# A change to a kernel

A Trainium2 kernel in raw Bass. Each change is traced through the code before it is run; then its result is given, and at the end why.

## The inputs

From the reference program:

~~~python
D_MODEL = 1024
BATCH = 1
SEQ = 1024
DEPTH = 1
SB_HEAD_DIM = 64
SB_WIDTH = D_MODEL // 4
SB_HEADS = SB_WIDTH // SB_HEAD_DIM
SB_BLOCK = 128
DN_HEAD_DIM = 128
DN_WIDTH = D_MODEL // 2
DN_HEADS = DN_WIDTH // DN_HEAD_DIM
DN_CONV = 4
DN_CHUNK = 64
HG_VAL_DIM = 64
HG_KEY_DIM = 64
HG_WIDTH = D_MODEL // 4
HG_HEADS = HG_WIDTH // HG_VAL_DIM
HG_KEY_WIDTH = HG_HEADS * HG_KEY_DIM
HG_CHUNK = 16
D_MIX = SB_WIDTH + DN_WIDTH + HG_WIDTH
SPLIT_SIZES = (SB_WIDTH, SB_WIDTH, SB_WIDTH,
               3 * DN_WIDTH, DN_WIDTH, DN_HEADS, DN_HEADS,
               HG_KEY_WIDTH, HG_KEY_WIDTH, HG_WIDTH, HG_WIDTH)
D_IN_PROJ = sum(SPLIT_SIZES)
D_FF = -(-8 * D_MODEL // (3 * 256)) * 256
EPS = 1e-6
kernel_name = "hybrid_sb_gdn_hgrn2_trunk"
_drawn_inputs = setup_inputs
def setup_inputs(seed: int = 0) -> dict:
    key = jax.random.key(seed)
    ks = jax.random.split(key, 20)
    f32 = jnp.float32
    def gain(k, shape):
        return 1.0 + 0.02 * jax.random.normal(k, shape, f32)
    dt = jnp.exp(jax.random.uniform(ks[6], (DEPTH, DN_HEADS), f32, math.log(1e-3), math.log(1e-1)))
    return {
        "x": jax.random.normal(ks[0], (BATCH, SEQ, D_MODEL), f32),
        "norm1": gain(ks[1], (DEPTH, D_MODEL)),
        "w_in": jax.random.normal(ks[2], (DEPTH, D_MODEL, D_IN_PROJ), f32) * D_MODEL ** -0.5,
        "sb_gain": gain(ks[3], (DEPTH, SB_HEAD_DIM)),
        "dn_conv": jax.random.normal(ks[4], (DEPTH, DN_CONV, 3 * DN_WIDTH), f32) * DN_CONV ** -0.5,
        "dn_a_log": jnp.log(jax.random.uniform(ks[5], (DEPTH, DN_HEADS), f32, 1.0, 16.0)),
        "dn_dt_bias": dt + jnp.log(-jnp.expm1(-dt)),
        "dn_gain": gain(ks[7], (DEPTH, DN_HEAD_DIM)),
        "hg_lb_logits": 0.1 * jax.random.normal(ks[8], (DEPTH, HG_KEY_WIDTH), f32),
        "hg_gain": gain(ks[9], (DEPTH, HG_VAL_DIM)),
        "w_out": jax.random.normal(ks[10], (DEPTH, D_MIX, D_MODEL), f32) * D_MIX ** -0.5,
        "norm2": gain(ks[11], (DEPTH, D_MODEL)),
        "w_gate": jax.random.normal(ks[12], (DEPTH, D_MODEL, D_FF), f32) * D_MODEL ** -0.5,
        "w_up": jax.random.normal(ks[13], (DEPTH, D_MODEL, D_FF), f32) * D_MODEL ** -0.5,
        "w_down": jax.random.normal(ks[14], (DEPTH, D_FF, D_MODEL), f32) * D_FF ** -0.5,
        "final_norm": gain(ks[15], (D_MODEL,)),
    }
def setup_inputs(seed=0):
    import zlib
    import numpy as np
    out = dict(_drawn_inputs(seed))
    spreads = {}
    factors = {'norm1': 3.024,
     'sb_gain': 5.097,
     'dn_gain': 7.365,
     'hg_gain': 8.0,
     'norm2': 4.456,
     'final_norm': 2.861}
    for name, (base, spread) in spreads.items():
        noise = np.random.default_rng([zlib.crc32(name.encode()), seed]).standard_normal(out[name].shape)
        drawn = base * np.exp(spread * noise) if base else spread * noise
        out[name] = __import__('jax').numpy.asarray(drawn.astype(out[name].dtype))
    for name, factor in factors.items():
        out[name] = (out[name] * factor).astype(out[name].dtype)
    return out
~~~

## The kernel

This version passes the check below. Parts that the changes do not touch are left out, as marked.

~~~python
import concourse.bass as bass
from concourse import mybir
from contextlib import ExitStack
F32 = mybir.dt.float32
F32R = mybir.dt.float32r
BF16 = mybir.dt.bfloat16
I32 = mybir.dt.int32
ALU = mybir.AluOpType
ACT = mybir.ActivationFunctionType
AX = mybir.AxisListType
ds = bass.ds
P = 128
HALF = 512
EPS = 1e-6
LEVELS = 7
def trunk_program(nc, a, out):
    T, D = a["x"].shape[1:]
    F = a["w_gate"].shape[2]
    NT, KT, NF = T // P, D // P, F // P
    SBH = 4
    SBD = a["sb_gain"].shape[1]
    DNH = a["dn_a_log"].shape[1]
    HGD = a["hg_gain"].shape[1]
    SBW, DNW, HGW = SBH * SBD, DNH * P, D // 4
    NC = 3 * DNW // P
    C_DN = 3 * SBW
    C_Z = C_DN + 3 * DNW
    C_AB = C_Z + DNW
    C_HQ = C_AB + 2 * DNH
    C_HF, C_HI, C_HG = C_HQ + HGW, C_HQ + 2 * HGW, C_HQ + 3 * HGW
    def tile_of(kind, j, first, per_pass, at):
        return kind, first + j * P, per_pass * P, at + j * P
# ... lines 33 to 44 stand in the diff
    TM = SB_AT + SBW
    UNITS = []
    for hp in range(2):
        for q in range(NT):
            for at in range(0, (q + 1) * P, HALF):
# ... lines 50 to 66 stand in the diff
    ntok, nend = before(TOKM, NH), before(ENDS, NH)
    tm_dram = nc.dram_tensor("projected_tm", [T, TM], F32, kind="Internal").ap()
    cm_dram = nc.dram_tensor("projected_cm", [HK_AT + 2, P, T], F32, kind="Internal").ap()
    gc_dram = nc.dram_tensor("decay_rows", [NT * DNH, P], F32, kind="Internal").ap()
    w_in = a["w_in"][0].rearrange("(k p) n -> p k n", p=P)
# ... lines 72 to 77 left out
    with ExitStack() as ctx:
        sems = {}
# ... lines 80 to 83 left out
        act_h = sb("act_h", [P, KT, T], F32R)
        act_l = sb("act_l", [P, KT, T], F32R)
# ... lines 86 to 89 left out
        ff_h = sb("ff_h", [P, 2, T], F32R)
        ff_l = sb("ff_l", [P, 2, T], F32R)
        w_raw = sb("w_raw", [P, 2, KT, P])
        ident = sb("ident", [P, P])
# ... lines 94 to 124 left out
            def carve(*shape):
                n = 1
                for s in shape:
                    n *= s
                v = area[:, at[0]:at[0] + n]
                at[0] += n
                assert at[0] <= AREA, (at[0] / 256)
                if len(shape) == 2:
                    v = v.rearrange("p (a b) -> p a b", b=shape[1])
                if len(shape) == 3:
                    v = v.rearrange("p (a b c) -> p a b c", b=shape[1], c=shape[2])
                return v
            return carve, used
        carve, used = carver()
# ... lines 139 to 142 left out
        carve, used = carver()
# ... lines 144 to 150 left out
        raw_2 = carve(2 * KT, P).rearrange("p (f k) c -> p f k c", f=2)
# ... lines 152 to 155 left out
        T1 = (act_h[:, 0:4, HALF:], act_l[:, 0:4, HALF:], ff_wide[:, 2:4, :].rearrange("p f (k c) -> p (f k) c", c=HALF))
        lo_cols, hi_cols = slice(0, HALF), slice(HALF, T)
        def quarters(v):
            return v.rearrange("p a k c -> p (a k c)").rearrange("p (q c) -> p q c", c=HALF)
        def rows_of(v):
# ... lines 161 to 166 stand in the diff
        last_h, last_l = (v.rearrange("p k c -> p (k c)").rearrange("p (f c) -> p f c", c=T) for v in T2[0:2])
        final_row = gs[:, 0:2, :].rearrange("p a b -> p (a b)")
        last_junk = raw_2[:, 0, 0:4, :].rearrange("p k c -> p (k c)")
        carve, used = carver()
        sb_t = carve(6, T)
        v_tm = carve(NT, SBW)
        raw = carve(2, T + 3)
# ... lines 174 to 176 left out
        cs = carve(2, HALF)
        cact = carve(2, HALF)
        tm_stage = carve(2, 4, P)
        ab_t = cv[:, :, :].rearrange("p a b -> p (a b)")
# ... lines 181 to 186 stand in the diff
        kT = carve(2 * DNH, P).rearrange("p (z h) c -> p z h c", z=2)
        xy, xy_last, tb0 = carve(DNH, 32), carve(DNH, 64), carve(DNH, 64)
        tb1 = carve(2 * DNH, 64).rearrange("p (z h) c -> p z h c", z=2)
        at = carve(2 * DNH, P).rearrange("p (z h) c -> p z h c", z=2)
# ... lines 191 to 204 left out
        gate = carve(DNW + HGW)
# ... lines 206 to 209 left out
        def bank(n):
            return banks[n // 2][:, n % 2, :]
        for name in ("consts", "gain_loaded", "small_loaded", "norm_ssq", "norm_ln", "norm_rstd", "norm_xn",
                     "norm_turned", "norm_h", "norm_l", "w_loaded0", "w_loaded1", "wh_ready", "wl_ready", "dense_done", "dense_evac",
                     "small_turned", "small_ready", "ab_low"):
# ... lines 215 to 221 stand in the diff
            sem(f"x_loaded{n}")
        for name in """rows_loaded gains_loaded o_stored0 o_stored1 gr_loaded pa_loaded pb_loaded kt_loaded0 kt_loaded1 qt_loaded hin_loaded0 hin_loaded1
# ... lines 224 to 229 left out
                raw_loaded0 raw_loaded1 use_done fh fl s_made silu ffv copied c11 c22 c21 t_raw t_high t_low_pool
                half_sum""".split():
            sem(name)
        def absolute_value(e, dst, src):
            return e.tensor_scalar(dst.bitcast(I32), src.bitcast(I32), 0x7fffffff, None, ALU.bitwise_and)
        block = ctx.enter_context(nc.Block())
        def reach(e, name, count):
            if not isinstance(count, int) or count > 0:
                e.wait_ge(sems[name], count)
        def load_tile(e, w, b, src):
            reach(e, "wl_ready", w - 1)
            e.dma_start(w_raw[:, b, :, 0:NAB] if w == W_AB else w_raw[:, b], src).then_inc(sems[f"w_loaded{b}"], 16)
# ... lines 242 to 248 stand in the diff
            e.wait_ge(sems["wh_ready"], w + 1)
            if w == W_AB:
                e.tensor_tensor(w_h[:, b, :, NAB:2 * NAB], w_raw[:, b, :, 0:NAB], w_h[:, b, :, 0:NAB].bitcast(F32), ALU.subtract).then_inc(sems["wl_ready"], 1)
                return
            e.tensor_tensor(w_l[:, b], w_raw[:, b], w_h[:, b].bitcast(F32), ALU.subtract).then_inc(sems["wl_ready"], 1)
        def dense_part(e, w, b, th, dst, first, last):
            if first == 0:
                e.wait_ge(sems["wl_ready"], w + 1)
            cols = slice(th * HALF, (th + 1) * HALF)
# ... lines 258 to 265 left out
            if last == KT:
                mm.then_inc(sems["dense_done"], 1)
        def dense_half(e, w, b, th, dst):
            dense_part(e, w, b, th, dst, 0, KT)
        def norm_stats(e, which, n):
# ... lines 271 to 275 left out
            dst, src = (junk_2, x_sb[:, n, :].rearrange("p (k c) -> p k c", c=P)) if which else (junk, x_sb[:, n, :])
            e.activation(dst, src, ACT.Square, accum_out=ssq[:, n:n + 1]).then_inc(sems["norm_ssq"], 1)
# ... lines 278 to 282 left out
        def norm_high(e, which, n):
            e.wait_ge(sems["norm_turned"], which * NT + n + 1)
            e.activation(act_h[:, :, n * P:(n + 1) * P], banks[n % 2][:, :, :].rearrange("p a (k c) -> p (a k) c", c=P),
                         ACT.Copy).then_inc(sems["norm_h"], 1)
# ... lines 287 to 304 left out
        def norm_low(e, which, n):
            e.wait_ge(sems["norm_h"], which * NT + n + 1)
            e.tensor_tensor(act_l[:, :, n * P:(n + 1) * P], banks[n % 2][:, :, :].rearrange("p a (k c) -> p (a k) c", c=P),
                            act_h[:, :, n * P:(n + 1) * P].bitcast(F32), ALU.subtract).then_inc(sems["norm_l"], 1)
# ... lines 309 to 408 left out
                e.wait_ge(sems["dense_done"], m + 1)
# ... lines 410 to 444 left out
        def decay_dve(e):
# ... lines 446 to 454 left out
            e.scalar_tensor_tensor(out=beta[:, :, :], in0=ab_tm[:, :, DNH:], scalar=0.0, in1=ab_s[:, :, DNH:],
                                        op0=ALU.min, op1=ALU.subtract).then_inc(sems["decay_dve"], 1)
# ... lines 457 to 465 left out
            e.tensor_tensor(rest[:, :, :], rest[:, :, :], gc[:, :, :], ALU.subtract).then_inc(sems["decay_dve"], 1)
# ... lines 467 to 487 left out
        def before_mixer_act(e):
            e.wait_ge(sems["q_sq"], before(IS_Q, NH))
# ... lines 490 to 497 left out
        def before_mixer_dve(e):
            e.wait_ge(sems["q_sq"], before(IS_Q, NH))
# ... lines 500 to 508 left out
        Z, AT, O, TURN = [bank(2), bank(3)], [bank(4), bank(5)], bank(6), bank(7)
        Ov = O[:, 0:2 * P].rearrange("p (u h d) -> p u h d", u=2, h=2)
# ... lines 511 to 527 stand in the diff
        def lead_tile(e, w):
            if w < W_OUT:
                load_tile(e, w, w % 2, mix_tile(w))
        def mix_free(e, k, th):
            last = k - 2 + th if k == NH else k - 2
            if last < 0:
                e.wait_ge(sems["dense_evac"], 2 * W_P1 - 1 + th)
            elif BY_DVE[last]:
                e.wait_ge(sems["act_ready"], before(GATED, last + 1))
# ... lines 537 to 542 stand in the diff
            hp, q, hh, at, n = UNITS[k]
            return hp * NT + q
        def load_early(e):
            e.wait_ge(sems["gc_stored"], 16)
            e.wait_ge(sems["act_stored0"], 16 * ((before(IS_Q, NH) + before(IS_K, NH)) // 2))
            e.wait_ge(sems["z_done"], NH // 2)
            e.dma_start(gr[:, :, :], gc_dram[0:DNH, :].partition_broadcast(P)).then_inc(sems["gr_loaded"], 16)
            e.dma_start(kT[:, 0], cm_dram[K_AT:K_AT + DNH, :, 0:P].rearrange("a p c -> p a c")).then_inc(sems["kt_loaded0"], 16)
            e.dma_start(qT[:, :, :], cm_dram[Q_AT:Q_AT + DNH, :, 0:P].rearrange("a p c -> p a c")).then_inc(sems["qt_loaded"], 16)
        def lead_sync(e):
            def store_act(k):
                at = (Q_AT if IS_Q[k] else K_AT - DNH) + CHANNEL[k]
                reach(e, "act_ready", before(GATED, k + 1))
# ... lines 556 to 565 stand in the diff
                    mix_taken(e, k - 1)
                    mix_taken(e, k)
# ... lines 568 to 578 stand in the diff
                reach(e, "o_evac", u + 1)
                e.dma_start(tm_dram[q * P:(q + 1) * P, SB_AT + hp * P:SB_AT + (hp + 1) * P],
# ... lines 581 to 587 stand in the diff
                    load_out(e, 0, 0)
                if 2 <= k < NH + 2 and (IS_Q[k - 2] or IS_K[k - 2]):
                    store_act(k - 2)
                if 2 <= k < NH + 2 and IS_F[k - 2]:
# ... lines 592 to 603 stand in the diff
            def scores(k):
                reach(e, "take_ready", k)
                for j in range(2):
                    hp, q, hh, at, n = UNITS[k + j]
                    rows = slice(hh * SBD, (hh + 1) * SBD)
                    first = (NT - 1 - q) * P + at
                    mm = e.matmul(Z[j][:, 0:n], sb_t[rows, hp, q * P:(q + 1) * P], sb_t[rows, 2 + hp, first:first + n],
# ... lines 611 to 622 left out
            def weigh(k):
# ... lines 624 to 628 left out
                for j in range(n // P):
                    m = NT - 1 - q + at // P + j
                    mm = e.matmul(Ov[:, u % 2, hh, :], wt[:, k % 2, j * P:(j + 1) * P],
                                  v_tm[:, m, hp * P + hh * SBD:hp * P + (hh + 1) * SBD],
# ... lines 633 to 655 stand in the diff
                    turn(k - 2)
                if 2 <= k < NH + 2:
                    weigh(k - 2)
        def mix_act(e):
            e.wait_ge(sems["k_zero"], 2)
            def forgotten(k):
                reach(e, f"hk_stored{k % 2}", 16 * sum(1 for n in range(k % 2, k, 2) if IS_F[n]))
            def take_dense(k):
                s, kind = k // 2, KINDS[k]
                e.wait_ge(sems["dense_done"], 2 * W_P1 + k + 1)
                if kind in ("swish", "swish_chan"):
                    reach(e, "act_ready", before(GATED, k - 1))
# ... lines 668 to 678 stand in the diff
                    ins = e.activation(cs[:, k % 2, :], bank(k % 2), ACT.Sigmoid, scale=-1.0)
                ins.then_inc(sems[f"mix_evac{k % 2}"], 1)
            def sticks(k):
# ... lines 682 to 684 left out
                e.activation(keep[:, k % 2, 0:n], Z[k % 2][:, 0:n], ACT.Sigmoid, scale=-SBD ** -0.5).then_inc(sems["keep_ready"], 1)
                reach(e, "a_ready", k - 1)
                e.activation(take[:, k % 2, 0:n], Z[k % 2][:, 0:n], ACT.Sigmoid, scale=SBD ** -0.5).then_inc(sems["take_ready"], 1)
            def weights(k):
# ... lines 689 to 691 left out
                e.activation(wt[:, k % 2, 0:n], AT[k % 2][:, 0:n], ACT.Copy).then_inc(sems["wt_ready"], 1)
            def conv_gate(k):
                reach(e, "conv_done", before(CONV, k + 1))
                reach(e, "act_ready", before(GATED, k - 1))
                forgotten(k)
                e.activation(cs[:, k % 2, :], cv[:, k % 2, :], ACT.Sigmoid).then_inc(sems["sg_ready"], 1)
            def query_squares(k):
                reach(e, "tm_turned", before(TURNED, k + 1))
                reach(e, "q_sq", before(IS_Q, k))
                for j in range(4):
                    ins = e.activation(junk_q[:, j, :], TURN[:, j * P:(j + 1) * P], ACT.Square,
# ... lines 703 to 709 stand in the diff
                    ins = e.activation(junk_q[:, j, :], tm_stage[:, k % 2, j, :], ACT.Square,
                                       accum_out=ssq_qk[:, 1, (k % 2) * 4 + j, CHANNEL[k] - DNH:CHANNEL[k] - DNH + 1])
                ins.then_inc(sems["k_sq"], 1)
            def out_squares(k):
# ... lines 714 to 717 left out
                for hh in range(2):
                    ins = e.activation(junk_o[:, hh, :], o_stage[:, u % 2, hh * SBD:(hh + 1) * SBD], ACT.Square,
                                       accum_out=ssq_sb[:, q, 2 * hp + hh:2 * hp + hh + 1])
                ins.then_inc(sems["o_sq"], 1)
            for k in range(NH + 5):
                if 1 <= k <= NH:
                    take_dense(k - 1)
                if 2 <= k < NH + 2:
# ... lines 726 to 733 stand in the diff
                    query_squares(k - 3)
                if 4 <= k < NH + 4 and IS_K[k - 4]:
                    key_squares(k - 4)
                if 4 <= k < NH + 4 and ENDS[k - 4]:
                    out_squares(k - 4)
# ... lines 739 to 745 stand in the diff
            e.wait_ge(sems["z_done"], NH // 2)
            e.wait_ge(sems["conv_done"], before(CONV, NH))
            e.wait_ge(sems["a_turned"], NH)
            e.wait_ge(sems["av_done"], NH)
        def mixed_to_dram(e):
            e.wait_ge(sems["cm_stored"], 16 * 4)
            for half in range(2):
                e.wait_ge(sems[f"tm_stored{half}"], 16 * (ntok // 2))
                e.wait_ge(sems[f"o_stored{half}"], 16 * (nend // 2))
                e.wait_ge(sems[f"act_stored{half}"], 16 * ((before(IS_Q, NH) + before(IS_K, NH)) // 2))
                e.wait_ge(sems[f"hk_stored{half}"], 16 * (before(IS_F, NH) // 2))
            e.wait_ge(sems["gc_stored"], 16)
            e.wait_ge(sems["q_sq"], before(IS_Q, NH))
# ... lines 759 to 761 left out
        def mix_pool(e):
            def left_after(k):
                hp, q, hh, at, n = UNITS[k]
                reach(e, "left_ready", k + 1)
                reach(e, "take_ready", k + 1)
# ... lines 767 to 774 stand in the diff
            def stick_left(k):
# ... lines 776 to 782 left out
            def convolve(k):
# ... lines 784 to 789 left out
                reach(e, "act_ready", before(GATED, k - 1))
                e.tensor_scalar(cv[:, k % 2], raw[:, s % 2, at + 3:at + 3 + HALF], cw[:, 3, ch:ch + 1], None, ALU.mult).then_inc(sems["conv_step"], 1)
                for tap in range(2, -1, -1):
                    e.wait_ge(sems["conv_step"], 3 * n + 3 - tap)
                    ins = e.scalar_tensor_tensor(out=cv[:, k % 2], in0=raw[:, s % 2, at + tap:at + tap + HALF],
                                                 scalar=cw[:, tap, ch:ch + 1], in1=cv[:, k % 2], op0=ALU.mult, op1=ALU.add)
                    ins.then_inc(sems["conv_step" if tap else "conv_done"], 1)
            def gated(k):
# ... lines 798 to 804 stand in the diff
                else:
                    reach(e, "tm_turned", before(TURNED, k - 1))
                    reach(e, f"act_stored{k % 2}", 16 * sum(1 for n in range(k % 2, k, 2) if IS_Q[n] or IS_K[n]))
                src = cv[:, k % 2] if kind == "conv" else bank(k % 2)
                e.tensor_tensor(dst, src, cs[:, k % 2], ALU.mult).then_inc(sems["act_ready"], 1)
            def stage_tok(k):
                reach(e, "tm_turned", before(TURNED, k + 1))
                reach(e, f"tm_stored{k % 2}", 16 * (before(TOKM, k) // 2))
                reach(e, "k_sq", before(IS_K, k - 1))
                e.tensor_copy(tm_stage[:, k % 2], TURN.rearrange("p (j c) -> p j c", c=P)).then_inc(sems["tm_ready"], 1)
# ... lines 815 to 820 left out
            for k in range(NH + 4):
                if 3 <= k < NH + 3 and ENDS[k - 3]:
                    take_out(k - 3)
                if 1 <= k <= NH and CONV[k - 1]:
# ... lines 825 to 831 stand in the diff
        def heads(v):
# ... lines 833 to 847 left out
        LAST = LEVELS - 1
# ... lines 849 to 852 left out
        def mixer_sync(e):
# ... lines 854 to 857 left out
            def load_rows(c):
                reach(e, "vb", c)
                reach(e, "kd", c)
                e.dma_start(pa[:, :], tm_dram[c * P:(c + 1) * P, 0:2 * DNW]).then_inc(sems["pa_loaded"], 16)
            def load_rest(c):
# ... lines 863 to 866 left out
                e.dma_start(pb[:, :], tm_dram[c * P:(c + 1) * P, 2 * DNW:]).then_inc(sems["pb_loaded"], 16)
            def load_keys(c):
                reach(e, "ks_done", c - 1)
                reach(e, "kq_done", c - 1)
                e.dma_start(kT[:, c % 2], cm_dram[K_AT:K_AT + DNH, :, c * P:(c + 1) * P].rearrange("a p c -> p a c")).then_inc(sems[f"kt_loaded{c % 2}"], 16)
            def load_queries(c):
                reach(e, "kq_done", c)
                reach(e, "qd", c)
                e.dma_start(qT[:, :, :], cm_dram[Q_AT:Q_AT + DNH, :, c * P:(c + 1) * P].rearrange("a p c -> p a c")).then_inc(sems["qt_loaded"], 16)
            def load_channels(c):
# ... lines 877 to 882 left out
                e.dma_start(hin[:, c % 2], cm_dram[HQ_AT:HQ_AT + 6, :, c * P:(c + 1) * P].rearrange("a p c -> p a c")).then_inc(sems[f"hin_loaded{c % 2}"], 16)
# ... lines 884 to 901 left out
        def mixer_pe(e):
# ... lines 903 to 944 left out
            def scores(c, q):
# ... lines 946 to 950 left out
                for n in range(2):
# ... lines 952 to 956 left out
                    for g in range(2):
                        for hh in range(2):
                            rows = slice(hh * 64, hh * 64 + 64)
# ... lines 960 to 987 left out
                e.wait_ge(sems["at"], c + 1)
# ... lines 989 to 1254 left out
        def mixer_dve(e):
# ... lines 1256 to 1317 left out
            def take(c, lv):
# ... lines 1319 to 1323 left out
                for hh in range(2):
# ... lines 1325 to 1328 left out
                    else:
                        ins = e.copy_predicated(sc[:, hh], ident[:, :].bitcast(I32).unsqueeze(1).to_broadcast([P, 2, P]),
# ... lines 1331 to 1343 left out
            def new_state(c):
                e.wait_ge(sems["su_done"], c + 1)
                for h in range(DNH):
                    ins = e.scalar_tensor_tensor(out=state[:, h, :], in0=state[:, h, :], scalar=whole[:, c, h:h + 1],
# ... lines 1348 to 1354 left out
            def with_decay(c):
# ... lines 1356 to 1358 left out
                for h in range(DNH):
                    ins = e.scalar_tensor_tensor(out=mm_[:, h, :], in0=bank(2)[:, h * P:(h + 1) * P], scalar=d_all[:, c, h:h + 1],
# ... lines 1361 to 1371 left out
            def final(c, n, src, scalar, width, at, gate_of, name):
                for h in range(n):
                    cols = slice(h * width, (h + 1) * width)
                    ins = e.scalar_tensor_tensor(out=mix[:, at + h * width:at + (h + 1) * width], in0=src[:, cols], scalar=scalar[:, h:h + 1],
# ... lines 1376 to 1480 left out
        def mixer_pool(e):
# ... lines 1482 to 1497 left out
            def gates(c):
# ... lines 1499 to 1501 left out
                for at_, n in ((0, DNW), (DNW, HGW)):
                    src = pb[:, (Z_AT if at_ == 0 else G_AT) - 2 * DNW:]
                    ins = e.tensor_tensor(gate[:, at_:at_ + n], src[:, 0:n], gain_row[:, SBW + at_:SBW + at_ + n], ALU.mult)
# ... lines 1505 to 1583 left out
        def out_product(e, i):
            n, t = i // NT, i % NT
            rows = slice(t * P, (t + 1) * P)
# ... lines 1587 to 1594 left out
            for half in range(2):
                e.wait_ge(sems["wl_ready"], W_OUT + 4 * n + 2 * half + 2)
                for k in range(4):
                    h, l = act_h[:, 4 * half + k, rows], act_l[:, 4 * half + k, rows]
                    e.matmul(out_bank(i), h, OUT_H[n][half][:, k, :], start=(half == 0 and k == 0), stop=False)
                    e.matmul(out_bank(i), h, OUT_L[n][half][:, k, :], start=False, stop=False)
                    mm = e.matmul(out_bank(i), l, OUT_H[n][half][:, k, :], start=False, stop=(half == 1 and k == 3))
# ... lines 1602 to 1608 stand in the diff
            for i in range(4, NO):
# ... lines 1610 to 1612 left out
        def out_act(e):
            e.wait_ge(sems["ho_done"], NT)
# ... lines 1615 to 1621 stand in the diff
                norm_length(e, 1, n)
                if n >= 2:
# ... lines 1624 to 1637 left out
        def split_gate(e, f):
            b = (W_FF + f) % 2
            e.wait_ge(sems[f"w_loaded{b}"], 16 * ((W_OUT + 1 - b) // 2 + (1 if b else 3)))
            e.activation(w_h[:, b], w_raw[:, b], ACT.Copy).then_inc(sems["wh_ready"], 1)
# ... lines 1642 to 1651 left out
        PAIRS = NF // 2
# ... lines 1653 to 1672 left out
        def raw_use(u):
            s, i = USE[u]
            raw = raw_of(s)
# ... lines 1676 to 1697 left out
        def slot_free(e, u):
# ... lines 1699 to 1702 left out
            elif FOURS[s]:
                e.wait_ge(sems["use_done"], len(ORDER) * WINDEX[s] + i + 1)
            else:
                e.wait_ge(sems["gu_done"], (3, 4, 7, 8)[2 * s + i // 2])
# ... lines 1707 to 1713 stand in the diff
                kind, p = SEGMENTS[s]
                e.wait_ge(sems["fl"], max(FIRST_USE[s - 1] - 4, 0))
                if s == 2:
                    e.wait_ge(sems["wl_ready"], W_FF + 2)
                for f in range(2):
                    if kind == "down":
                        rows = w_down[:, 2 * p + f, :].rearrange("p (k c) -> p k c", c=P)
                    else:
                        rows = src[kind][:, :, ds((2 * p + f) * P, P)]
                    e.dma_start(raw_of(s)[:, f], rows).then_inc(sems[f"raw_loaded{s % 2}"], 16)
            e.wait_ge(sems["ff_low"], 4 * PAIRS)
            e.dma_start(final_row, a["final_norm"].partition_broadcast(P)).then_inc(sems["gain_loaded"], 16)
        def ff_pe(e):
            def whole(m, u, th, dst, first=0, last=KT):
                cols = slice(th * HALF, (th + 1) * HALF)
# ... lines 1729 to 1751 left out
            def product(s, i):
# ... lines 1753 to 1756 left out
                if i == 0:
                    if kind == "gate" and p > 1:
                        e.wait_ge(sems["silu"], silu_made(p - 1, 1))
                    else:
                        e.wait_ge(sems["ffv"], 1 if kind == "gate" else ff_made(p - 1, 1 if p > 1 else 2))
# ... lines 1762 to 1786 left out
            def down(s):
# ... lines 1788 to 1790 left out
                for c, (t, n) in enumerate(down_order(p)):
# ... lines 1792 to 1794 left out
                    rows = slice(t * P, (t + 1) * P)
# ... lines 1796 to 1892 left out
        def ff_pool(e):
# ... lines 1894 to 1896 left out
            def ff_low(p, q):
                f, th = q // 2, q % 2
                cols = slice(th * HALF, (th + 1) * HALF)
# ... lines 1900 to 1934 left out
        def ff_dve(e):
# ... lines 1936 to 1944 left out
            def sums(s, which):
                w = WINDEX[s]
                raw = raw_of(s)
# ... lines 1948 to 2120 left out
                e.dma_start(raw_2[:, f], w_up[:, :, f * P:(f + 1) * P]).then_inc(sems["raw_loaded1"], 16)
# ... lines 2122 to 2180 left out
~~~

## The check

Each version is built for the chip and then run in the instruction-level simulator with its race detector on. The run must end, and the outputs must be finite and agree with the reference within bounds. A version can fail by a data race, a semaphore race, a deadlock, NaN or inf, wrong values, a read of memory that it has not written, or a refusal by the build. The simulator fills memory that was never written with NaN and refuses most reads of bytes that still belong to an earlier tile. The race detector takes semaphore waits and drains, with what follows from them, as order. Queue order serves between TensorE's matmuls and transposes, except in the row-tile case below; on another engine it does not order a compute instruction's write after an earlier compute instruction's read, whatever the distance. It also counts as data races, when nothing orders them, two engines on one PSUM bank and 32-partition quadrant, reads included; two matmuls from different row tiles of one tiling mode into one bank and quadrant; and two Pool instructions in which different Q7 cores both read or both write the same 16 partitions, the cores being counted from each operand's start partition. A wait on an engine's compute instruction covers its earlier compute instructions. Most reads of SBUF or PSUM bytes last written under another tensor's name are refused, padding included.

## Change 1, to the kernel above

~~~diff
--- before.py
+++ after.py
@@ -33,12 +33,13 @@
     Z_AT, G_AT, I_AT = 2 * DNW, 3 * DNW, 3 * DNW + HGW
     Q_AT, K_AT, HQ_AT, HF_AT, HK_AT = 0, DNH, 2 * DNH, 2 * DNH + 2, 2 * DNH + 4
     dn = [tile_of("conv", j, C_DN, NC // 2, 0) for j in range(NC // 2)]
-    zz = [tile_of("swish", j, C_Z, 2, Z_AT) for j in range(2)]
-    SLOTS = [dn[0], zz[0], dn[1], tile_of("plain", 0, C_HI, 1, I_AT), dn[2], tile_of("swish_chan", 0, C_HQ, 1, HQ_AT),
-             dn[3], tile_of("chan", 0, C_HF, 1, HF_AT), dn[4], tile_of("gate", 0, C_HG, 1, G_AT), dn[5], zz[1]]
-    NS = len(SLOTS)
-    NH = 4 * NS
+    SLOTS = [dn[0], tile_of("swish_chan", 0, C_HQ, 1, HQ_AT), dn[1], dn[2], dn[3], tile_of("chan", 0, C_HF, 1, HF_AT), dn[4], dn[5]]
+    ROWS = [("swish", C_Z, Z_AT), ("swish", C_Z + HGW, Z_AT + HGW), ("plain", C_HI, I_AT), ("gate", C_HG, G_AT)]
+    NS, NC_RUN, NR_RUN = len(SLOTS), 8, 4
+    RUN = NC_RUN + NR_RUN
+    NH = RUN * len(ROWS)
     W_AB, W_P1, W_OUT = 0, 7, 7 + 2 * NS
+    D_OUT = 2 * W_P1 + NH
     W_FF = W_OUT + 8
     NAB = 2 * DNH
     SB_AT = 3 * DNW + 2 * HGW
@@ -50,17 +51,21 @@
                 for hh in range(2):
                     UNITS.append((hp, q, hh, at, min((q + 1) * P - at, HALF)))
     assert len(UNITS) == NH
-    KINDS = [SLOTS[k // 2 % NS][0] for k in range(NH)]
+    BY_ROWS = [k % RUN >= NC_RUN for k in range(NH)]
+    SLOT = [k // RUN * (NC_RUN // 2) + k % RUN // 2 for k in range(NH)]
+    KINDS = [ROWS[k // RUN][0] if BY_ROWS[k] else SLOTS[SLOT[k] % NS][0] for k in range(NH)]
     CONV = [kind == "conv" for kind in KINDS]
     GATED = [kind in ("conv", "swish", "swish_chan") for kind in KINDS]
     BY_DVE = [kind in ("swish", "swish_chan") for kind in KINDS]
-    CHANNEL = [(NC // 2) * (k // 2 // NS) + (SLOTS[k // 2 % NS][1] - C_DN) // P if CONV[k] else -1 for k in range(NH)]
+    CHANNEL = [(NC // 2) * (SLOT[k] // NS) + (SLOTS[SLOT[k] % NS][1] - C_DN) // P if CONV[k] else -1 for k in range(NH)]
     IS_Q = [0 <= ch < DNH for ch in CHANNEL]
     IS_K = [DNH <= ch < 2 * DNH for ch in CHANNEL]
     IS_F = [kind == "chan" for kind in KINDS]
-    TURNED = [kind in ("conv", "swish", "plain", "gate") for kind in KINDS]
-    TOKM = [t and not q for t, q in zip(TURNED, IS_Q)]
-    WHOLE = [not t for t in TURNED]
+    TURNED = CONV
+    STAGED = [t and not q for t, q in zip(TURNED, IS_Q)]
+    TOKM = [t or r for t, r in zip(STAGED, BY_ROWS)]
+    WHOLE = [not (t or r) for t, r in zip(TURNED, BY_ROWS)]
+    SLOT_END = [max(k for k in range(NH) if SLOT[k] == m and not BY_ROWS[k]) for m in range(2 * NS)]
     ENDS = [hh == 1 and at + n == (q + 1) * P for hp, q, hh, at, n in UNITS]
     def before(items, k):
         return sum(1 for u in items[:max(k, 0)] if u)
@@ -161,6 +166,8 @@
             return v.rearrange("p a c -> p (a c)").rearrange("p (q c) -> p q c", c=HALF)
         OUT_H = ((quarters(w_h[:, :, :, :]), rows_of(ff_h[:, :, :])), (turns[:, 0, 0], turns[:, 0, 1]))
         OUT_L = ((quarters(w_l[:, :, :, :]), rows_of(ff_l[:, :, :])), (turns[:, 1, 0], turns[:, 1, 1]))
+        ROW_H, ROW_L = (v[:, :, :].rearrange("p a c -> p (a c)").rearrange("p (k c) -> p k c", c=HGW) for v in (ff_h, ff_l))
+        ROW_RAW = raw_2[:, :, :, :].rearrange("p f k c -> p (f k c)").rearrange("p (k c) -> p k c", c=HGW)
         OUT_RAW = (quarters(w_raw[:, :, :, :]), quarters(raw_2[:, :, :, :]))
         MOVING = {"p1": (act_h[:, 0:4, lo_cols], act_l[:, 0:4, lo_cols]), "p2": (act_h[:, 4:8, lo_cols], act_l[:, 4:8, lo_cols]),
                   "p3": (act_h[:, 4:8, hi_cols], act_l[:, 4:8, hi_cols]), "p4": T4[0:2], "p5": T1[0:2], "p6": T2[0:2], "p7": T3[0:2]}
@@ -181,6 +188,7 @@
         cw_rows = carve(P)
         cw = carve(4, NC)
         o_stage = carve(2, P)
+        row_stage = carve(2, HALF)
         junk_q, junk_o = carve(4, P), carve(2, SBD)
         carve, used = carver()
         span, egr, gr, mm_, qT = (carve(DNH, P) for _ in range(5))
@@ -215,7 +223,7 @@
             sem(name)
         for name in ("z_done", "keep_ready", "take_ready", "left_ready", "a_ready", "a_turned", "wt_ready", "av_done", "o_evac",
                      "mix_evac0", "mix_evac1", "conv_step", "conv_done", "sg_ready", "act_ready",
-                     "tm_turned", "tm_ready", "tm_stored0", "tm_stored1", "cm_stored", "act_stored0", "act_stored1", "hk_stored0", "hk_stored1",
+                     "tm_turned", "tm_ready", "rh_ready", "rl_ready", "tm_stored0", "tm_stored1", "cm_stored", "act_stored0", "act_stored1", "hk_stored0", "hk_stored1",
                      "q_sq", "k_sq", "o_sq", "k_zero"):
             sem(name)
         for n in range(NT // 2):
@@ -242,7 +250,8 @@
         def split_high(e, w, b, used=True):
             e.wait_ge(sems[f"w_loaded{b}"], 8 * (w - b) + 16)
             if used:
-                reach(e, "dense_done", 2 * (w - 1) + (1 if w == 2 else 0))
+                last = 2 * (w - 1) + (1 if w == 2 else 0)
+                reach(e, "dense_done", 2 * W_P1 + SLOT_END[w - W_P1 - 2] + 1 if w >= W_P1 + 2 else last)
             cols = slice(0, NAB if w == W_AB else P)
             e.activation(w_h[:, b, :, cols], w_raw[:, b, :, cols], ACT.Copy).then_inc(sems["wh_ready"], 1)
         def split_low(e, w, b):
@@ -511,17 +520,48 @@
         def load_out(e, n, half):
             if n == 1 or half == 0:
                 e.wait_ge(sems["wl_ready"], W_OUT + n * (2 * half + 2))
+            else:
+                e.wait_ge(sems["rl_ready"], 2 * len(ROWS))
             rows = w_out[:, 4 * half:4 * half + 4, n * HALF:(n + 1) * HALF]
             e.dma_start(OUT_RAW[half], rows).then_inc(sems["raw_loaded1" if half else "w_loaded0"], 16)
         def out_high(e, n, j):
             half, at = j // 2, 2 * (j % 2)
-            e.wait_ge(sems["raw_loaded1" if half else "w_loaded0"], 16 * (n + 1 if half else (W_OUT + 1) // 2 + n + 1))
+            e.wait_ge(sems["raw_loaded1" if half else "w_loaded0"], 16 * (len(ROWS) + n + 1 if half else (W_OUT + 1) // 2 + n + 1))
             e.activation(OUT_H[n][half][:, at:at + 2, :], OUT_RAW[half][:, at:at + 2, :], ACT.Copy).then_inc(sems["wh_ready"], 1)
         def out_low(e, n, j):
             half, at = j // 2, 2 * (j % 2)
             e.wait_ge(sems["wh_ready"], W_OUT + 4 * n + j + 1)
             e.tensor_tensor(OUT_L[n][half][:, at:at + 2, :], OUT_RAW[half][:, at:at + 2, :],
                             OUT_H[n][half][:, at:at + 2, :].bitcast(F32), ALU.subtract).then_inc(sems["wl_ready"], 1)
+        def load_rows_of(e, g):
+            reach(e, "rl_ready", 2 * g)
+            e.dma_start(ROW_RAW, w_in[:, :, ds(ROWS[g][1], HGW)]).then_inc(sems["raw_loaded1"], 16)
+        def rows_high(e, g, part):
+            e.wait_ge(sems["raw_loaded1"], 16 * (g + 1))
+            reach(e, "dense_done", 2 * W_P1 + RUN * g if g else 0)
+            ks = slice(4 * part, 4 * part + 4)
+            e.activation(ROW_H[:, ks, :], ROW_RAW[:, ks, :], ACT.Copy).then_inc(sems["rh_ready"], 1)
+        def rows_low(e, g, part):
+            e.wait_ge(sems["rh_ready"], 2 * g + part + 1)
+            ks = slice(4 * part, 4 * part + 4)
+            e.tensor_tensor(ROW_L[:, ks, :], ROW_RAW[:, ks, :], ROW_H[:, ks, :].bitcast(F32), ALU.subtract).then_inc(sems["rl_ready"], 1)
+        def dense_rows(e, k, dst):
+            g, part = k // RUN, k % RUN - NC_RUN
+            for j in range(2):
+                rows = slice((2 * part + j) * P, (2 * part + j + 1) * P)
+                cols = dst[:, j * HGW:(j + 1) * HGW]
+                for n in range(KT):
+                    e.wait_ge(sems["rl_ready"], 2 * g + n // 4 + 1)
+                    e.matmul(cols, act_h[:, n, rows], ROW_H[:, n, :], start=(n == 0), stop=False)
+                    e.matmul(cols, act_h[:, n, rows], ROW_L[:, n, :], start=False, stop=False)
+                    mm = e.matmul(cols, act_l[:, n, rows], ROW_H[:, n, :], start=False, stop=(n == KT - 1))
+            mm.then_inc(sems["dense_done"], 1)
+        ROWS_SPLIT = (3, 5)
+        def next_split(k):
+            if k % RUN < NC_RUN - 2 or k % RUN == NC_RUN:
+                w = W_P1 + SLOT[k] + 1 if k % RUN < NC_RUN else W_P1 + k // RUN * (NC_RUN // 2) + NC_RUN // 2
+                return w if w < W_OUT else None
+            return None
         def mix_tile(w):
             i, (kind, col, per, at) = (w - W_P1) // NS, SLOTS[(w - W_P1) % NS]
             return w_in[:, :, ds(per * i + col, P)]
@@ -537,6 +577,9 @@
             else:
                 own = sum(1 for n in range(last % 2, last + 1, 2) if not BY_DVE[n])
                 e.wait_ge(sems[f"mix_evac{last % 2}"], own)
+        def rows_free(e, k):
+            held = max([n for n in range(k) if BY_ROWS[n] and n % 2 == k % 2], default=-1)
+            reach(e, f"tm_stored{k % 2}", 16 * sum(1 for n in range(k % 2, held + 1, 2) if TOKM[n]))
         def mix_taken(e, k):
             e.wait_ge(sems[f"mix_evac{k % 2}"], sum(1 for n in range(k % 2, k + 1, 2) if not BY_DVE[n]))
         def unit_of(k):
@@ -556,10 +599,10 @@
                 e.dma_start(cm_dram[at, :, (k % 2) * HALF:(k % 2 + 1) * HALF], cact[:, k % 2, :]).then_inc(sems[f"act_stored{k % 2}"], 16)
             def store_forget(k):
                 mix_taken(e, k)
-                e.dma_start(cm_dram[HK_AT + k // 2 // NS, :, (k % 2) * HALF:(k % 2 + 1) * HALF], cs[:, k % 2, :]).then_inc(sems[f"hk_stored{k % 2}"], 16)
+                e.dma_start(cm_dram[HK_AT + SLOT[k] // NS, :, (k % 2) * HALF:(k % 2 + 1) * HALF], cs[:, k % 2, :]).then_inc(sems[f"hk_stored{k % 2}"], 16)
             def store_chan(k):
                 s = k // 2
-                i, at = s // NS, SLOTS[s % NS][3]
+                i, at = SLOT[k] // NS, SLOTS[SLOT[k] % NS][3]
                 if GATED[k]:
                     reach(e, "act_ready", before(GATED, k + 1))
                 else:
@@ -568,11 +611,19 @@
                 e.dma_start(cm_dram[at + i:at + i + 1, :, :].rearrange("a p t -> p (a t)"),
                             raw[:, s % 2, 3:3 + T]).then_inc(sems["cm_stored"], 16)
             def store_tok(k):
-                i, (kind, col, per, at) = k // 2 // NS, SLOTS[k // 2 % NS]
-                at = (CHANNEL[k] - DNH) * P if kind == "conv" else per * i + at
-                reach(e, "tm_ready", before(TOKM, k + 1))
+                at = (CHANNEL[k] - DNH) * P
+                reach(e, "tm_ready", before(STAGED, k + 1))
                 e.dma_start(tm_dram[(k % 2) * HALF:(k % 2 + 1) * HALF, at:at + P]
                             .rearrange("(j p) c -> p j c", p=P), tm_stage[:, k % 2]).then_inc(sems[f"tm_stored{k % 2}"], 16)
+            def store_rows(k):
+                kind, col, at = ROWS[k // RUN]
+                first = 2 * (k % RUN - NC_RUN) * P
+                if GATED[k]:
+                    reach(e, "act_ready", before(GATED, k + 1))
+                else:
+                    mix_taken(e, k)
+                e.dma_start(tm_dram[first:first + 2 * P, at:at + HGW].rearrange("(j p) c -> p j c", p=P),
+                            row_stage[:, k % 2, :].rearrange("p (j c) -> p j c", c=HGW)).then_inc(sems[f"tm_stored{k % 2}"], 16)
             def store_out(k):
                 hp, q = UNITS[k][:2]
                 u = unit_of(k)
@@ -581,7 +632,7 @@
                             o_stage[:, u % 2]).then_inc(sems[f"o_stored{u % 2}"], 16)
             for w in range(W_P1, W_P1 + 3):
                 lead_tile(e, w)
-            load_out(e, 0, 1)
+            load_rows_of(e, 0)
             for k in range(NH + 5):
                 if k == NH:
                     load_early(e)
@@ -592,12 +643,19 @@
                     store_forget(k - 2)
                 if 2 <= k < NH + 2 and WHOLE[k - 2] and k % 2 == 1:
                     store_chan(k - 2)
-                if 4 <= k < NH + 4 and TOKM[k - 4]:
+                if 4 <= k < NH + 4 and STAGED[k - 4]:
                     store_tok(k - 4)
+                if 2 <= k < NH + 2 and BY_ROWS[k - 2]:
+                    store_rows(k - 2)
                 if 4 <= k < NH + 4 and ENDS[k - 4]:
                     store_out(k - 4)
-                if k < NH and k % 2 == 0:
-                    lead_tile(e, W_P1 + k // 2 + 3)
+                if k < NH and k % 2 == 0 and next_split(k):
+                    lead_tile(e, next_split(k) + 2)
+                if k < NH and k % RUN == NC_RUN - 1:
+                    if k // RUN + 1 < len(ROWS):
+                        load_rows_of(e, k // RUN + 1)
+                    else:
+                        load_out(e, 0, 1)
         def mix_pe(e):
             e.wait_ge(sems["small_ready"], 6)
             e.wait_ge(sems["decay_dve"], 8)
@@ -633,23 +691,21 @@
                                   start=(hh == 0 and at == 0 and j == 0), stop=(at + (j + 1) * P == (q + 1) * P), skip_group_check=True)
                 mm.then_inc(sems["av_done"], 1)
             def turn(k):
-                reach(e, "tm_ready", before(TOKM, k))
+                reach(e, "tm_ready", before(STAGED, k))
                 reach(e, "q_sq", before(IS_Q, k))
-                if GATED[k]:
-                    reach(e, "act_ready", before(GATED, k + 1))
-                    src = cact[:, k % 2, :]
-                else:
-                    mix_taken(e, k)
-                    src = raw[:, k // 2 % 2, 3 + (k % 2) * HALF:3 + (k % 2 + 1) * HALF]
+                reach(e, "act_ready", before(GATED, k + 1))
                 for j in range(4):
-                    mm = e.transpose(TURN[:, j * P:(j + 1) * P], src[:, j * P:(j + 1) * P], ident[:, :])
+                    mm = e.transpose(TURN[:, j * P:(j + 1) * P], cact[:, k % 2, j * P:(j + 1) * P], ident[:, :])
                 mm.then_inc(sems["tm_turned"], 1)
             for k in range(NH + 3):
                 if k < NH:
                     if k % 2 == 0:
                         scores(k)
                     mix_free(e, k, k % 2)
-                    dense_half(e, W_P1 + k // 2, (W_P1 + k // 2) % 2, k % 2, bank(k % 2))
+                    if BY_ROWS[k]:
+                        dense_rows(e, k, bank(k % 2))
+                    else:
+                        dense_half(e, W_P1 + SLOT[k], (W_P1 + SLOT[k]) % 2, k % 2, bank(k % 2))
                 if 1 <= k <= NH:
                     turn_weights(k - 1)
                 if 2 <= k < NH + 2 and TURNED[k - 2]:
@@ -668,11 +724,14 @@
                     forgotten(k)
                     e.activation(cs[:, k % 2, :], bank(k % 2), ACT.Sigmoid).then_inc(sems["sg_ready"], 1)
                     return
+                if BY_ROWS[k]:
+                    rows_free(e, k)
+                    e.activation(row_stage[:, k % 2, :], bank(k % 2), ACT.Sigmoid if kind == "gate" else ACT.Copy).then_inc(sems[f"mix_evac{k % 2}"], 1)
+                    return
                 reach(e, "cm_stored", 16 * (before(WHOLE, 2 * (s - 1)) // 2))
                 reach(e, "conv_done", before(CONV, 2 * (s - 1)))
                 reach(e, "tm_turned", before(TURNED, 2 * (s - 1)))
-                ins = e.activation(raw[:, s % 2, 3 + (k % 2) * HALF:3 + (k % 2 + 1) * HALF], bank(k % 2),
-                                   ACT.Sigmoid if kind == "gate" else ACT.Copy)
+                ins = e.activation(raw[:, s % 2, 3 + (k % 2) * HALF:3 + (k % 2 + 1) * HALF], bank(k % 2), ACT.Copy)
                 if IS_F[k]:
                     reach(e, "act_ready", before(GATED, k - 1))
                     forgotten(k)
@@ -703,7 +762,7 @@
                                        accum_out=ssq_qk[:, 0, (k % 2) * 4 + j, CHANNEL[k]:CHANNEL[k] + 1])
                 ins.then_inc(sems["q_sq"], 1)
             def key_squares(k):
-                reach(e, "tm_ready", before(TOKM, k + 1))
+                reach(e, "tm_ready", before(STAGED, k + 1))
                 reach(e, "q_sq", before(IS_Q, k))
                 reach(e, "k_sq", before(IS_K, k))
                 for j in range(4):
@@ -726,8 +785,10 @@
                     weights(k - 2)
                 if k < NH:
                     sticks(k)
-                    if k % 2 == 0 and W_P1 + k // 2 + 1 < W_OUT:
-                        split_high(e, W_P1 + k // 2 + 1, (W_P1 + k // 2 + 1) % 2)
+                    if k % 2 == 0 and next_split(k):
+                        split_high(e, next_split(k), next_split(k) % 2)
+                    if k % RUN in ROWS_SPLIT:
+                        rows_high(e, k // RUN, ROWS_SPLIT.index(k % RUN))
                 if 1 <= k <= NH and CONV[k - 1]:
                     conv_gate(k - 1)
                 if 3 <= k < NH + 3 and IS_Q[k - 3]:
@@ -739,7 +800,7 @@
         def mostly_mixed(e):
             e.wait_ge(sems["cm_stored"], 16 * 4)
             for half in range(2):
-                e.wait_ge(sems[f"tm_stored{half}"], 16 * (before(TOKM, NH - 2) // 2))
+                e.wait_ge(sems[f"tm_stored{half}"], 16 * (before(TOKM, NH - NR_RUN) // 2))
                 e.wait_ge(sems[f"act_stored{half}"], 16 * ((before(IS_Q, NH) + before(IS_K, NH)) // 2))
                 e.wait_ge(sems[f"hk_stored{half}"], 16 * (before(IS_F, NH) // 2))
             e.wait_ge(sems["gc_stored"], 16)
@@ -767,8 +828,10 @@
                 reach(e, "a_turned", k - 1)
                 e.tensor_tensor(att[:, k % 2, 0:n], take[:, k % 2, 0:n], rem[:, hh, at:at + n], ALU.mult).then_inc(sems["a_ready"], 1)
             for k in range(NH):
-                if k % 2 == 0 and W_P1 + k // 2 + 1 < W_OUT:
-                    split_low(e, W_P1 + k // 2 + 1, (W_P1 + k // 2 + 1) % 2)
+                if k % 2 == 0 and next_split(k):
+                    split_low(e, next_split(k), next_split(k) % 2)
+                if k % RUN in ROWS_SPLIT:
+                    rows_low(e, k // RUN, ROWS_SPLIT.index(k % RUN))
                 left_after(k)
         def mix_dve(e):
             e.wait_ge(sems["k_zero"], 2)
@@ -798,7 +861,10 @@
                 s, kind = k // 2, KINDS[k]
                 reach(e, "sg_ready", before(GATED, k + 1))
                 dst = cact[:, k % 2, :]
-                if kind == "swish_chan":
+                if kind == "swish":
+                    rows_free(e, k)
+                    dst = row_stage[:, k % 2, :]
+                elif kind == "swish_chan":
                     reach(e, "cm_stored", 16 * (before(WHOLE, 2 * (s - 1)) // 2))
                     reach(e, "tm_turned", before(TURNED, 2 * (s - 1)))
                     dst = raw[:, s % 2, 3 + (k % 2) * HALF:3 + (k % 2 + 1) * HALF]
@@ -825,7 +891,7 @@
                     convolve(k - 1)
                 if k < NH:
                     stick_left(k)
-                if 3 <= k < NH + 3 and TOKM[k - 3]:
+                if 3 <= k < NH + 3 and STAGED[k - 3]:
                     stage_tok(k - 3)
                 if 1 <= k <= NH and GATED[k - 1]:
                     gated(k - 1)
@@ -1602,7 +1668,7 @@
             mm.then_inc(sems["dense_done"], 1)
         def out_add(e, i):
             n, t = i // NT, i % NT
-            e.wait_ge(sems["dense_done"], 2 * W_OUT + i + 1)
+            e.wait_ge(sems["dense_done"], D_OUT + i + 1)
             dst = x_sb[:, t, n * HALF:(n + 1) * HALF]
             e.tensor_tensor(dst, dst, out_bank(i), ALU.add).then_inc(sems["x1_ready"], 1)
         def out_pe(e):
@@ -1615,7 +1681,7 @@
             for j in range(4):
                 out_high(e, 1, j)
             for f in range(2):
-                e.wait_ge(sems["dense_done"], 2 * W_OUT + NT)
+                e.wait_ge(sems["dense_done"], D_OUT + NT)
                 split_gate(e, f)
             for n in range(NT):
                 norm_stats(e, 1, n)
@@ -1707,7 +1773,7 @@
         def product_done(e, s, i):
             e.wait_ge(sems["use_done"], len(ORDER) * WINDEX[s] + i + 1)
         def raw_loaded(e, s):
-            e.wait_ge(sems[f"raw_loaded{s % 2}"], 32 * (s // 2 + 2 * (s % 2)))
+            e.wait_ge(sems[f"raw_loaded{s % 2}"], 32 * (s // 2) + 16 * (len(ROWS) + 4) * (s % 2))
         def ff_sync(e):
             src = {"gate": w_gate, "up": w_up}
             for s in range(2, len(SEGMENTS)):
~~~

### Trace

1. Hunks in order.
- Tables: `SLOTS` has 8 entries, `ROWS` has 4, RUN=12, and `D_OUT` is new. `SLOT`, `BY_ROWS`, `STAGED`, `TOKM`, `WHOLE` and `SLOT_END` are new or redefined.
- Views: `ROW_H`/`ROW_L` lie on `ff_h`/`ff_l`, `ROW_RAW` on `raw_2`. `row_stage` adds 1024 floats to the mixing carve.
- Semaphores `rh_ready` and `rl_ready` are added. The `split_high` wait changes.
- `load_out`, `out_high`, the row helpers, `next_split` and `rows_free` change or appear.
- The Sync stores, PE `turn`/`dense_rows`, ACT `take_dense`, Pool splits, DVE `gated` and `stage_tok` condition change.
- `mostly_mixed`, `out_add`, the `out_act` wait and `raw_loaded` are recounted.

2. Constants. Units per `hp`: q 0..3 give 1 span and q 4..7 give 2, so 12 spans, times 2 `hh`, times 2 `hp` = 48. NH = 12*4 = 48, so the assert holds. W_OUT = 23 and W_FF = 31. D_OUT = 14+48 = 62, which equals the old 2*31. Both W_OUT and W_FF stay odd, so `b` keeps its parity.

3. Channels. Runs cover slots 0-3, 4-7, 8-11, 12-15. Conv channels are 0,1,2 / 3,4,5 / 6,7,8 / 9,10,11. `IS_Q` is k=0,1,4,5,6,7,12,13. `IS_K` is 16..19, 24, 25, 28, 29. `IS_F` is 14, 15, 38, 39, and swish_chan is 2, 3, 26, 27. `WHOLE` has 8 entries, giving 4 `cm_stored` stores, as `16 * 4` expects. STAGED has 16 entries and TOKM 32, or 16 per parity, so `ntok // 2` fits.

4. Are all weight tiles split? `next_split` gives k=0,2,4→8,9,10; 8→11; 12,14,16→12,13,14; 20→15; 24,26,28→16..18; 32→19; 36,38,40→20..22; 44→23=W_OUT→None. Loads are 7,8,9, then `next_split(k) + 2` reaches 22 and `lead_tile` drops the rest. Each tile is loaded and split once, in order.

5. Does `split_high` overwrite weights in use? Tile w replaces w-2, which is slot w-9. `SLOT_END[w - W_P1 - 2]` for w=9 is 1, so the wait is dense_done ≥ 16. For w=11 it is SLOT_END[2]=5, so 20. For w=22 it is SLOT_END[13]=39, so 54. PE increments once per k, rows included. Tile 8 keeps 14. These are the last readers of each buffer.

6. Row weights. `raw_2` has 2*8*128 = 2048 floats = 8*256, and `ff_h` has 2*1024 = 2048, so the views fit. `load_rows_of(g)` waits rl_ready 2g. Pool reaches that at k=12(g-1)+5 and Sync asks at 12(g-1)+7. `rows_high(g)` waits dense_done 14+12g, the last row product of the previous group. `rows_low` follows `rh_ready`, so it inherits that wait. The old code already issued `load_out(e, 0, 1)` into `raw_2` at the same point, so the first load finds it free. Earlier users of `ff_h` are not printed.

7. Counts on `raw_loaded1`: 4 row loads, then load_out 0 and 1, then two up loads. `out_high` waits 16*(4+n+1). `raw_loaded(s=1)` waits 0+16*8 = 128 = eight loads. `w_loaded0` before the output weights has tiles 0..22 even = 12 = (23+1)//2, and `w_loaded1` has 11 = (24-1)//2. All agree.

8. `dense_rows`: stationary `act_h[:, n, rows]` is 128x128, moving is 256 columns, and each output is half a bank. The second `start` clears the bank's bits. The Trainium skill's PSUM page says bits are cleared but data kept, and group j=0 is already complete. Part p covers tokens 256p..256p+255, and `store_rows` writes from `first = 2*p*P`. The layout `(j c)` matches on both sides. Three products are kept (hh, hl, lh).

9. Bank reuse. `mix_free` for a swish row waits `act_ready` at that row. For plain and gate rows it waits `mix_evac`, incremented by the new ACT branch. The final tiles 44..47 are now gate, so the `else` arm counts them.

10. `row_stage` reuse. `rows_free(10)`: held=8, count 1. `rows_free(20)`: held=10, count 2. `rows_free(22)`: n=8,10,16,18,20, count 5 = 80. `rows_free(46)` counts 15. Does Sync issue these in k order? Iteration 22 issues `store_tok(18)` then `store_rows(20)`, so yes.

11. Could two stores in flight on one `tm_stored` semaphore confuse a wait? tok18 and rows20 can overlap, yet the next even-parity value awaited is 80, covering both. `stage_tok(24)` waits 96 with only rows22 outstanding. `stage_tok(42)` waits 208 with only tok40. `rows_free(44)` waits 176, and tok36 was issued only after `stage_tok(36)` saw 176. No in-between value is asked here.

12. `mostly_mixed` asks 16*(28//2)=224. Tok42 and rows44 may both be in flight, so 224 could be met by a mixture. For Sync, `store_rows(46)` already waited `mix_evac0`, whose ACT instruction follows `rows_free(46)` ≥ 240; 47 does the same for parity 1. PE passes `wt_ready` 48, raised after both, and DVE passes `av_done`. Pool's `left_after(47)` waits `take_ready` 48, raised before `take_dense(47)`, so parity 1 would stay open on Pool alone. The callers are in left-out lines; nothing printed makes Pool a caller.

13. Deadlock. DVE `gated(22)` at iteration 23 needs rows20, stored by Sync at 22. That needs DVE iteration 21 work (`stage_tok(18)`, `gated(20)`). ACT `take_dense(34)` at 35 needs Sync 34, which needs DVE 33 and ACT 33. Sync 43 needs Pool k=41. No cycle appears.

14. `raw` and `cact`. Rows skip `raw`. Slots still use `k // 2 % 2`, and the waits up to 2*(s-1) cover older users. `turn` now handles only conv tiles, all GATED and in `cact`. Both stores needing SLOT (`store_forget`, `store_chan`) use it: k=27 gives SLOT 9, i=1. The removed `mix_taken` in `turn` guarded raw sources that no longer exist.

15. Space. `row_stage` adds 4 KiB, but the total and the offset of `raw_2` are left out, as are mixer buffers written just after `mostly_mixed`. Their overlap with `row_stage` cannot be formed.

16. Every printed count, view and ordering closes. The riskiest new access is the reuse of `row_stage` beside shared `tm_stored` counts, closed by `rows_free`. The remaining risk is the unseen carve offsets and the caller of `mostly_mixed`. A pass is the forecast.

Verdict before the run: it passes the check (chance of passing: 73 in 100).

### Result

The version failed with a semaphore race.

~~~text
SemaphoreRace: Pool (I-931) waits for semaphore $139 tm_stored1 >= 224, which can be met by SP (I-262) (incremented it to 224) and also by SP (I-264) (incremented it to 240): on hardware the wait may pass after either.
~~~

## Trying a fix

Step 12 found it. Pool evidently calls `mostly_mixed`: its wait is `tm_stored1` >= 224, SP I-262 is `store_tok(43)` (to 224), and I-264 is `store_rows(45)` (to 240). The repair must count both; counting all sixteen stores also frees `row_stage`.

~~~diff
--- before.py
+++ after.py
@@ -801,5 +801,5 @@
             e.wait_ge(sems["cm_stored"], 16 * 4)
             for half in range(2):
-                e.wait_ge(sems[f"tm_stored{half}"], 16 * (before(TOKM, NH - NR_RUN) // 2))
+                e.wait_ge(sems[f"tm_stored{half}"], 16 * (ntok // 2))
                 e.wait_ge(sems[f"act_stored{half}"], 16 * ((before(IS_Q, NH) + before(IS_K, NH)) // 2))
                 e.wait_ge(sems[f"hk_stored{half}"], 16 * (before(IS_F, NH) // 2))
~~~

`ntok // 2` is 16, so both parities wait for 256, the final printed count, and no later store can meet the wait instead. The last row stores need only mixing work that precedes the existing `av_done` wait or runs on Sync, so no cycle appears. The `stage_tok` and `rows_free` waits recount cleanly. What remains is a second fault in the left-out mixer or carve lines that this race hid. Chance of passing: 79 in 100.

The patched version passed the check.

The patched version passes: with 256 awaited, no later store can meet the wait. It was not run on a chip. It cures the fault but adds more order than the semaphore race needs, since `rows_free(46)` and `rows_free(47)` already make 240 safe on the two parities. Whether what Pool writes next overlaps `row_stage`, so that the last row stores must be awaited for their bytes too, rests on left-out lines. "The repair must count both" is too strong: holding `store_rows(45)` until 224 would also close the race. Pool's call was inferred from the message.

## Why change 1 failed

Among equal DMA increments such as these, one that a wait did not count, and that the waiter does not already know to have landed, is safe only if ordered after that wait or after the counted increments, and the Trainium skill's DMA page says that two DMAs in flight on one semaphore can fill a count together. `rows_free(45)` asks only for 176, so `store_rows(45)` is ordered neither after `store_tok(43)` has brought the count to 224 nor after Pool's wait. Before the change `stage_tok` waited for every earlier store of its parity. On a chip Pool could pass early; which bytes it then overwrites is not printed.

The trace in hindsight. Step 12 reached the fault and dropped it. It found that 224 "could be met by a mixture" and that "parity 1 would stay open on Pool alone". It then closed with "nothing printed makes Pool a caller", taking an unseen call as an absent one.

The printed code pointed the other way. `mixer_pool` begins a new phase whose `gates` reads `pb` and multiplies by `gain_row`. The printed `before_mixer_act` and `before_mixer_dve` are for other engines, and `mostly_mixed` and `mixed_to_dram` are the only printed guards between the phases that wait on the `tm_stored` semaphores. The change also lowered the count in one of them, from `NH - 2` to `NH - NR_RUN`, and that edit needed its own proof for any engine.

Its analysis of parity 0 stands. `sticks(47)` follows `take_dense(46)` on ACT, and that one waits for 240, which fits the message naming only `tm_stored1`.

Step 11's "No in-between value is asked here" holds for the in-loop waits only. Step 16's "Every printed count, view and ordering closes" contradicts step 12. Its "closed by `rows_free`" holds for the reuse of `row_stage` inside the loop, but not for the shared count that `mostly_mixed` awaits. The patched version changes only the phase-end count, and its pass fits step 11's in-loop analysis.

To carry over. When a change adds a second kind of DMA store to a shared semaphore, or lowers a phase-end count on it, check for each awaited value that the next store's increments come after the wait or after that value is reached, or that the waiter already knows them to have landed, on every engine that may run the wait. An opening found for one engine stays open until a printed line closes it.
